# A change to a kernel

A Trainium2 kernel in raw Bass. Each change is traced through the code before it is run; then its result is given, and at the end why.

## The inputs

From the reference program:

~~~python
D_MODEL = 1024
BATCH = 1
SEQ = 256
DEPTH = 2
D_FF = 2816
RWKV_HEADS = 8
RWKV_HEAD_DIM = 64
RWKV_WIDTH = RWKV_HEADS * RWKV_HEAD_DIM
RWKV_DECAY_RANK = 32
RWKV_A_RANK = 32
RWKV_GATE_RANK = 96
MLSTM_HEADS = 4
MLSTM_HEAD_DIM = 128
MLSTM_WIDTH = MLSTM_HEADS * MLSTM_HEAD_DIM
MLSTM_CONV = 4
MLSTM_CHUNK = 128
RWKV_COLS = 3 * RWKV_WIDTH + RWKV_DECAY_RANK + RWKV_A_RANK + RWKV_GATE_RANK
MLSTM_COLS = 4 * MLSTM_WIDTH + 2 * MLSTM_HEADS
GATE_COLS = 2 * D_MODEL
N_IN = RWKV_COLS + MLSTM_COLS + GATE_COLS
RMS_EPS = 1e-6
RWKV_GN_EPS = 64e-5
MLSTM_NORM_EPS = 1e-5
L2_EPS = 1e-12
kernel_name = 'hybrid_rwkv7_mlstm_macaron_adaln'
~~~

The reference program's inputs, by name, type and shape:

~~~text
x: float32 [1, 256, 1024]
c: float32 [1, 1024]
ada_w: float32 [2, 1024, 9216]
ada_b: float32 [2, 9216]
norm_g: float32 [2, 3, 1024]
ffn_w_in: float32 [2, 2, 1024, 5632]
ffn_w_out: float32 [2, 2, 2816, 1024]
mix_w_in: float32 [2, 1024, 5800]
rwkv_mu: float32 [2, 1696]
rwkv_w0: float32 [2, 512]
rwkv_w_up: float32 [2, 32, 512]
rwkv_a0: float32 [2, 512]
rwkv_a_up: float32 [2, 32, 512]
rwkv_g_up: float32 [2, 96, 512]
rwkv_k_k: float32 [2, 512]
rwkv_k_a: float32 [2, 512]
rwkv_r_k: float32 [2, 8, 64]
rwkv_ln_g: float32 [2, 512]
rwkv_ln_b: float32 [2, 512]
mlstm_conv_w: float32 [2, 4, 1024]
mlstm_conv_b: float32 [2, 1024]
mlstm_gate_b: float32 [2, 8]
mlstm_ln_g: float32 [2, 512]
branch_w_rwkv: float32 [2, 512, 1024]
branch_w_mlstm: float32 [2, 512, 1024]
mix_w_out: float32 [2, 1024, 1024]
final_g: float32 [1024]
~~~

## The kernel

This version passes the check below. Parts that the changes do not touch are left out, as marked.

~~~python
from contextlib import ExitStack
import numpy as np
import concourse.bass as bass
from concourse import mybir
F32 = mybir.dt.float32
ALU = mybir.AluOpType
ACT = mybir.ActivationFunctionType
AXX = mybir.AxisListType.X
P = 128
D = 1024
KT = D // P
T = 256
TT = T // P
DEPTH = 2
FF = 2816
NC = FF // P
PAIRS_FF = NC // 2
STEPS = PAIRS_FF + 1
RING_CELLS = 12
SLOT = 3 * D
FULLS = 8
END_BANKS = (1, 2, 3, 7)
RW = 512
NH = 4
C_WA = 3 * RW
C_G = C_WA + 64
C_Q = C_G + 96
C_K = C_Q + 512
C_V = C_K + 512
C_O = C_V + 512
C_IF = C_O + 512
C_GR = C_IF + 8
C_GM = C_GR + D
PROJ = [
    [(0, 256, 0), (512, 128, 256)],
    [(C_WA, 64, 0), (C_IF, 4, 64), (C_IF + 4, 4, 96), (C_G, 96, 128), (640, 128, 224)],
    [(768, 256, 0), (256, 128, 256)],
    [(384, 128, 0), (1024, 256, 128)],
    [(1280, 256, 0), (C_Q, 128, 256)],
    [(C_Q + 128, 384, 0)],
    [(C_K, 384, 0)],
    [(C_K + 384, 128, 0), (C_V, 256, 128)],
    [(C_V + 256, 256, 0), (C_O, 128, 256)],
    [(C_O + 128, 384, 0)],
]
WIDE = [max(at + w for _, w, at in block) for block in PROJ]
N_PROJ = len(PROJ)
U_GATES = NC + N_PROJ
U_BRANCH = U_GATES + KT
U_OUT = U_BRANCH + 4
# ... lines 51 to 57 stand in the diff
    last, places, held, had = [-1] * RING_CELLS, [], [], []
    def oldest(size, withheld):
        starts = [c for c in range(0, RING_CELLS, size) if not set(range(c, c + size)) & withheld]
        return min(starts, key=lambda c: max(last[c:c + size]))
    withheld = set()
    for u in range(DEPTH * USES):
        if u % USES == HELD_FROM:
            c = oldest(3, set())
            held.append(c)
            had.append(max(last[c:c + 3]))
            withheld = set(range(c, c + 3))
        if u % USES == HELD_TO:
            withheld = set()
        size = CELLS[u % USES]
        c = oldest(size, withheld)
        places.append((c, max(last[c:c + size])))
        last[c:c + size] = [u] * size
    return places, held, had
RING, HELD, HELD_BEFORE = ring_places()
PAIRS = (("k 1", 2, 0, (2, 0), (2, 128)), ("q 1", 0, 1, (5, 128), (5, 256)), ("mk 0", 2, 0, (6, 0), (6, 128)),
         ("mk 1", 0, 1, (6, 256), (7, 0)),
         ("gates 0", 0, 0, 0, None),
         ("gates 1", 2, 1, 1, None))
PAIR_NAMES = [pair[0] for pair in PAIRS]
def pair_before(label, buffers):
    i, at = PAIR_NAMES.index(label), 2 if buffers else 1
    return next((PAIR_NAMES[n] for n in reversed(range(i)) if PAIRS[n][at] == PAIRS[i][at]), None)
def pair_uses(label):
    _, _, _, top, bottom = PAIRS[PAIR_NAMES.index(label)]
    return [U_GATES + top] if bottom is None else [NC + b for b in sorted({top[0], bottom[0]})]
GATE_PLACES = (("num", 5), ("n", 8), ("a", 8), ("b", 8), ("c", 8), ("d", 8), ("e", 8), ("f", 9), ("h", 7),
               ("i", 4), ("j", 5), ("k", 5), ("tail", 13))
GATE_BANK = (2, 3, 6, 7, 6, 7, 6, 7)
def gate_steps(place):
    first = 32
    for name, n in GATE_PLACES:
        if name == place:
            return range(first, first + n)
        first += n
BLOCK = 512
WIDE_BLOCK = 1024
UNITS = 4
def ada_blocks(l, half):
    if half == 0:
        return [(l, 2 * D + n * WIDE_BLOCK) for n in range(2 if l else 0, 6)]
    return [(l, 8 * D)] + [(l + 1, n * WIDE_BLOCK) for n in range(4) if l + 1 < DEPTH]
ROW_TILES = 6
SUMS_BEFORE = {}
for _l in range(DEPTH):
    for _half in range(2):
        for _p in range(1, PAIRS_FF):
            SUMS_BEFORE[_l, _half, "up", _p] = len(SUMS_BEFORE)
        for _p in range(PAIRS_FF):
            SUMS_BEFORE[_l, _half, "down", _p] = len(SUMS_BEFORE)
T_BATCHES = ((0, 3), (3, 7), (7, 10), (10, 11))
ADA_BEFORE = {}
for _l in range(DEPTH):
    for _half in range(2):
        ADA_BEFORE[_l, _half] = sum(len(ada_blocks(l, h)) for l in range(DEPTH) for h in range(2)
                                    if (l, h) < (_l, _half))
ADA_PLACES = [("up", s, 1.0 if s == 1 else 1.9) for s in range(1, STEPS - 2)] + \
    [("down", p, 0.6 if p in (0, 3) else 1.1) for p in range(8)]
def units_at(l, half, kind, i):
    n, total = UNITS * len(ada_blocks(l, half)), sum(w for _, _, w in ADA_PLACES)
    before, done = 0.0, []
    for k, j, w in ADA_PLACES:
        if (k, j) == (kind, i):
            done = [int(n * b / total + 0.5) for b in (before, before + w)]
        before += w
    return range(*done) if done else range(0)
DECAY = float(np.exp(-0.5))
RMS_EPS = 1e-6
GN_EPS = 64e-5
ML_EPS = 1e-5
L2_EPS = 1e-12
NEG = -1e30
R_ADA, R_NORM, ROWS_A = 0, 72, 96
RB_MU, RB_MUWA, RB_MUG, RB_W0, RB_A0, RB_KK, RB_KA, RB_RK, RB_LNG, RB_LNB = 0, 12, 13, 14, 18, 22, 26, 30, 34, 38
RB_CW, RB_CB, RB_MLG, RB_BI, ROWS_B = 42, 74, 82, 86, 87
N_PARAM_DMAS = 20
class Steps:
    def __init__(self, name, numbers, sem):
        self.name, self.sem = name, sem
        self.known = numbers.get(name)
        self.numbers = numbers
        self.count = 0
        self.layer = None
        self.labels = {}
    def step(self, label=None, layer=None):
        self.count += 1
        if label is not None:
            key = (self.layer if layer is None else layer, label)
            assert key not in self.labels, key
            self.labels[key] = self.count
        return self.sem, 1
    def close(self):
        self.numbers[self.name] = self.labels
    def at(self, l, label):
        if self.known is None:
            return self.sem, 1
        return self.sem, self.known[(l, label)]
    def last(self, l=None):
        return self.sem, self.count
def trunk(nc, numbers, x_in, c_in, ada_w, ada_b, norm_g, ffn_w_in, ffn_w_out, mix_w_in, rwkv_mu, rwkv_w0,
          rwkv_w_up, rwkv_a0, rwkv_a_up, rwkv_g_up, rwkv_k_k, rwkv_k_a, rwkv_r_k, rwkv_ln_g, rwkv_ln_b,
          conv_w, conv_b, gate_b, mlstm_ln_g, branch_r, branch_m, w_out, final_g, out):
    with ExitStack() as ctx:
        def sb(name, shape):
            return ctx.enter_context(nc.sbuf_tensor(name, shape, F32))
        def sem(name):
            return ctx.enter_context(nc.semaphore(name))
        def view(flat, *shape):
            names = "abcd"[:len(shape)]
            return flat.rearrange("p (" + " ".join(names) + ") -> p " + " ".join(names),
                                  **dict(zip(names, shape)))
# ... lines 173 to 222 left out
        t_sums = view(y_both[:, :, :].rearrange("p a b -> p (a b)"), 4, 4, P)
        def carve(*shape):
            size = int(np.prod(shape))
            flat = arena[:, taken[0]:taken[0] + size]
            taken[0] += size
            assert taken[0] <= 16128, taken[0]
            return view(flat, *shape)
        w_sums = carve(2, 4, 4, 2 * P)
        hidT = carve(NC, T)
        t_first = carve(3, 4, P)
        t_last = carve(4, P)
        parts = [raw[:, 4 * q:4 * q + 4, 1:T + 1] for q in range(2)]
        sil = raw[:, 8:12, 1:T + 1]
        out_parts = raw[:, 0:8, 1:P + 1]
        d_sums = view(arena[:, 4096:8192], 2, 4, 4, P)
        t_hid = [t_first[:, p] for p in range(3)] + [t_sums[:, n] for n in range(4)] + \
            [t_first[:, p] for p in range(3)] + [t_last]
        y_r, y_m = y_both[:, 0:4, :], y_both[:, 4:8, :]
        def group_set(flat):
            return (view(flat[:, 0:1024], 2, TT, 2, P), view(flat[:, 1024:1536], 2, T),
                    view(flat[:, 1536:2048], 2, T), view(flat[:, 2048:3072], 2, 2, T))
        taken[0] = 0
        set_0 = carve(3072)
        v_tm = carve(4, TT, P)
        b_tm = carve(4, TT, P)
        region = taken[0]
        k_tm = carve(4, TT, P)
        az = carve(16, P)
        chain = taken[0]
        taken[0] = region
        layer_sets = [[group_set(set_0), group_set(ring[:, 1024 * held:1024 * held + SLOT])] for held in HELD]
        conv_in = carve(8, T + 3)
        qk_flat = carve(8 * T)
        rows_m = carve(6, T)
        wk = carve(4, P)
        c_aug = carve(NH, 129)
        q_in = carve(4, P)
        prep = taken[0]
        v_aug = carve(TT, NH, 129)
        sig_o = carve(4, T)
        e_t = carve(8, P)
        qk = view(qk_flat, 8, T)
        taken[0] = prep
        sw, cum, aa, kk, kp, d_neg = (carve(2, T) for n in range(6))
        taken[0] = chain
        mrb = carve(16, 64)
        o64 = carve(16, 32)
        mk = carve(16, P)
        xf = carve(16, 64)
        small = taken[0]
        px = carve(2, 16, 32)
        pt, xt, o32 = (carve(16, 32) for n in range(3))
        taken[0] = small
        uz = carve(16, P)
        h_s = carve(12, 64)
        qt = view(set_0[:, 1024:2048], 8, P)
        gt_s = view(set_0[:, 2048:2560], 8, 64)
        s_s = view(set_0[:, 2560:3072], 8, 64)
        diag = view(o64.rearrange("p a b -> p (a b)"), 8, 64)
        y_squares = view(mrb.rearrange("p a b -> p (a b)"), 2, 8, 64)
        ada_first = view(arena[:, 2048:2048 + 6 * 4 * BLOCK], 6, 4, BLOCK)
        out_sums = view(arena[:, 6144:6144 + 3 * 2048], 3, 4, 4, P)
        merged_sums = view(arena[:, 3072:5120], 4, 4, P)
        final_diag = view(raw[:, :, :].rearrange("p a b -> p (a b)")[:, 0:D], KT, P)
        scaled = view(arena[:, 0:KT * (T + 1)], KT, T + 1)
        quarters = view(xn[:, :, :].rearrange("p a b -> p (a b)"), 2, 4, 2, P)
        in_sums = view(ada_stage[:, :, :, :].rearrange("p a b c -> p (a b c)"), 2, 4, 4, P)
        in_t_sums = view(arena[:, 3072:5120], 4, 4, P)
        in_parts = view(xn[:, 1, 0:5 * P], 5, P)
        gate_parts = view(xn[:, 0, 0:4 * P], 4, P)
        shift_tmp = view(xn[:, 0, 0:512], 2, T)
        y_tmp = layer_sets[0][0][2]
        branch_gates = view(ada_stage[:, :, :, :].rearrange("p a b c -> p (a b c)"), KT, 2, T)
        merged = view(xn[:, :, :].rearrange("p a b -> p (a b)"), KT, T)
        yn_r = xn[:, :, 0:512]
        yn_m = xn[:, :, 512:1024]
        ps = ctx.enter_context(nc.psum_tensor("ps", [P, 8, 512], F32))
        def quad(b):
            return view(ps[:, b, :], 4, P)
        def duo(b):
# ... lines 303 to 308 stand in the diff
        ada_done = sem("ada_done")
        c_full = sem("c_full")
        x_full = sem("x_full")
        g_full = sem("g_full")
        params_full = sem("params_full")
        stored = sem("stored")
        gu_ready = sem("gu_ready")
        sil_ready = sem("sil_ready")
        hid_ready = sem("hid_ready")
        w_summed = sem("w_summed")
        t_summed = sem("t_summed")
        h_summed = sem("h_summed")
        x_products = sem("x_products")
        z_products = sem("z_products")
        x_copied = sem("x_copied")
        z_copied = sem("z_copied")
        parts_ready = sem("parts_ready")
        PE = Steps("pe_done", numbers, sem("pe_done"))
        DV = Steps("dve_done", numbers, sem("dve_done"))
        AC = Steps("act_done", numbers, sem("act_done"))
        PO = Steps("pool_done", numbers, sem("pool_done"))
        def slot(l, use, size=SLOT):
            at = 1024 * RING[l * USES + use][0]
            return ring[:, at:at + size]
        def full_of(l, use):
            return slot_full[(l * USES + use) % FULLS]
        def t_sums_done(l, name):
            return 4 * (1 + [(None, "start"), (0, "mixer"), (0, "half 1"), (1, "mixer")].index((l, name)))
        def landed(l, use):
            u = l * USES + use
            return full_of(l, use), 16 * sum(FILL[n % USES] for n in range(u % FULLS, u + 1, FULLS))
        def tile_weights(l, place):
            b, at = place
            return view(slot(l, NC + b, 8 * WIDE[b]), 8, WIDE[b])[:, :, at:at + P]
        def pair_weights(l, label):
            _, _, _, top, bottom = PAIRS[PAIR_NAMES.index(label)]
            if bottom is None:
                w = view(slot(l, U_GATES + top, 2048), 2, 8, P)
                return w[:, 0], w[:, 1]
            return tile_weights(l, top), tile_weights(l, bottom)
        def parts_of(label):
            if label == "gates 0":
                return gate_parts, gate_parts[:, 3, :]
            if label == "gates 1":
                return in_parts, in_parts[:, 3, :]
            return in_parts, in_parts[:, 3 + PAIR_NAMES.index(label) % 2, :]
        def up_use(half, p):
            return half * (NC + N_MIX) + p
        def down_use(half, p):
            return half * (NC + N_MIX) + PAIRS_FF + p
        def up_banks(p):
            return (0, 1, 2) if p % 2 else (4, 5, 6)
        def pairs_before(l, half, p):
            return (2 * l + half) * (PAIRS_FF - 1) + p - 1
        def up_weights(l, half, p):
            return view(slot(l, up_use(half, p), 4096), 8, 2, 2 * P)
        def down_weights(l, half, p):
            return view(slot(l, down_use(half, p), 2048), 2, 2, 4, P)
        def steps_before(l, half):
            return (2 * l + half) * STEPS
        def first_rows(col, n):
            return ada_w[0, n * 512:n * 512 + 512, col:col + BLOCK].rearrange("(k p) n -> p k n", p=P)
        def unit_rows(l, col, n):
            return ada_w[l, n * 256:n * 256 + 256, col:col + WIDE_BLOCK].rearrange("(k p) n -> p k n", p=P)
        def wide_stage(v):
            return view(ada_stage[:, v % 2].rearrange("p a b -> p (a b)"), 2, WIDE_BLOCK)
        def t_hid_done(l, half, p):
            batch = next(n for n, (_, end) in enumerate(T_BATCHES) if p < end)
            return 4 * ((2 * l + half) * len(T_BATCHES) + batch + 1)
# ... lines 378 to 383 stand in the diff
                if before >= 0:
                    sp.wait_ge(slot_free, before + 1)
                waited[0] = max(waited[0], before + 1)
                assert u < FULLS or waited[0] >= u - FULLS + 1, u
            def ffn(l, half):
                win = ffn_w_in[l:l + 1, half, :, :].rearrange("a (k p) (g n) -> p (a k) g n", p=P, g=2)
                for p in range(PAIRS_FF):
                    use, col = up_use(half, p), 2 * P * p
                    room(l, use)
                    rows = slice(KT // 2 if l == half == p == 0 else 0, KT)
                    for g in range(2):
                        sp.dma_start(up_weights(l, half, p)[:, rows, g, :], win[:, rows, g, col:col + 2 * P])\
                          .then_inc(full_of(l, use), 16)
                for p in range(PAIRS_FF):
                    use, row = down_use(half, p), 2 * P * p
                    room(l, use)
                    sp.dma_start(view(slot(l, use, 2048), 2, D),
                                 ffn_w_out[l:l + 1, half, row:row + 2 * P, :].rearrange("a (c p) n -> p (a c) n", p=P))\
                      .then_inc(full_of(l, use), 16)
            sp.dma_start(rows_c[:, :], c_in.rearrange("a (k p) -> (a k) p", p=P)).then_inc(c_full, 16)
            sp.dma_start(xn[:, :, :], x_in.rearrange("b (t p) d -> p (b t) d", p=P)).then_inc(x_full, 16)
            for u in (4, 5, 2, 3, 6, 7):
                sp.dma_start(ada_first[:, u - 2], first_rows(u // 2 * BLOCK, u % 2))\
                  .then_inc(first_full[u - 2], 16)
                if u == 5:
                    win = ffn_w_in[0:1, 0, :, :].rearrange("a (k p) (g n) -> p (a k) g n", p=P, g=2)
                    for g in range(2):
                        sp.dma_start(up_weights(0, 0, 0)[:, 0:KT // 2, g, :], win[:, 0:KT // 2, g, 0:2 * P])\
                          .then_inc(half_full, 16)
            for l in range(DEPTH):
                ll = bass.ds(l, 1)
                ffn(l, 0)
                win = mix_w_in[ll, :, :].rearrange("a (k p) n -> p (a k) n", p=P)
                for b, pieces in enumerate(PROJ):
                    use = NC + b
                    room(l, use)
                    dst = view(slot(l, use, 8 * WIDE[b]), 8, WIDE[b])
# ... lines 421 to 441 stand in the diff
                    sp.dma_start(view(slot(l, use, 2048), 8, 256),
                                 w_out[ll, :, n * 256:n * 256 + 256].rearrange("a (k p) n -> p (a k) n", p=P))\
                      .then_inc(full_of(l, use), 16)
                ffn(l, 1)
            for t in range(TT):
                for n in range(2):
                    sp.wait_ge(*(AC if n else DV).at("end", f"out {t} {n}"))
                    sp.dma_start(out[0, t * P:t * P + P, n * 512:n * 512 + 512], xn[:, t, n * 512:n * 512 + 512])\
                      .then_inc(stored, 16)
            sp.wait_ge(stored, TT * 2 * 16)
        @block.gpsimd
        def _(po):
            def fill(tile, value, label=None):
                if PO.last(None)[1]:
                    po.wait_ge(*PO.last(None))
                po.memset(tile, value).then_inc(*PO.step(label))
            def keep(tile, op, base, pattern, cm, other, label=None):
                po.wait_ge(*PO.last(None))
                po.affine_select(out=tile, in_=tile, compare_op=op, fill=other, base=base,
                                 pattern=pattern, channel_multiplier=cm).then_inc(*PO.step(label))
            for u in range(2):
                po.dma_start(ada_stage[:, u], first_rows(0, u)).then_inc(ada_full[u], 16)
            fill(ident[:, :], 0.0)
            keep(ident[:, :], ALU.not_equal, 0, [[-1, P]], 1, 1.0, "ident")
            fill(ones[:, :], 1.0, "ones")
            for n, value in enumerate((RMS_EPS, GN_EPS, ML_EPS, float(np.log(2.0 ** 8)))):
                fill(eps[:, n:n + 1], value, "eps" if n == 3 else None)
            fill(spread[:, :], 0.0)
            for q in range(4):
                keep(spread[:, :], ALU.not_equal, -32 * q, [[-1, 32]], 1, 1.0, "spread" if q == 3 else None)
            fill(rows_b[:, :], 0.0, "rows_b")
            fill(cols_m[:, :], 0.0)
            fill(raw[:, :, 0:1], 0.0)
            fill(raw_wa[:, 0:1], 0.0)
            fill(raw_g[:, 0:1], 0.0)
            fill(reset[:, :], 1.0)
            keep(view(reset[:, :], 4, 64), ALU.is_gt, 0, [[0, 4], [1, 64]], 0, 0.0)
            fill(headsum[:, :], 1.0)
            keep(headsum[:, 64:128], ALU.is_ge, -64, [[0, 64]], 1, 0.0)
            keep(headsum[:, 0:64], ALU.is_ge, 63, [[0, 64]], -1, 0.0)
            fill(ident2[:, :], 0.0)
            keep(ident2[:, :], ALU.not_equal, 0, [[-1, 64]], 1, 1.0)
            keep(ident2[:, :], ALU.not_equal, -64, [[-1, 64]], 1, 1.0)
            po.wait_ge(*PO.last(None))
            po.tensor_tensor(view(quarters_of[:, :], NH, 32), ident[:, 64:68].unsqueeze(2).broadcast_to([P, NH, 32]),
                             ident[:, 96:100].unsqueeze(2).broadcast_to([P, NH, 32]), ALU.add).then_inc(*PO.step())
            fill(neg_mask[:, :], 0.0)
            keep(neg_mask[:, :], ALU.is_ge, 0, [[1, P]], -1, NEG)
            def diagonal_blocks(tile, size):
                v = view(tile, P // size, size)
                keep(v, ALU.is_ge, 0, [[-size, P // size], [0, size]], 1, 0.0)
                keep(v, ALU.is_ge, size - 1, [[size, P // size], [0, size]], -1, 0.0)
            def of_chunks(tile):
                for c in range(2):
                    po.wait_ge(*PO.last(None))
                    rows = slice(64 * c, 64 * c + 64)
                    po.tensor_copy(tile[rows, :], full[rows, rows]).then_inc(*PO.step())
            def of_blocks(tile):
                for r in range(4):
                    po.wait_ge(*PO.last(None))
                    rows = slice(32 * r, 32 * r + 32)
                    po.tensor_copy(tile[rows, :], full[rows, rows]).then_inc(*PO.step())
            full = y_r[:, 0, 0:P]
            for n, first in enumerate((0, 1, 0)):
                fill(full, 1.0)
                keep(full, ALU.is_ge, -first, [[1, P]], -1, 0.0)
                diagonal_blocks(full, 64)
                of_chunks(mask_t[:, n, :])
            for n, size in enumerate((16, 32)):
                fill(full, 1.0)
                keep(full, ALU.is_ge, -1, [[-1, P]], 1, 0.0)
                diagonal_blocks(full, size)
                of_blocks(mask_n[:, n, :])
            po.wait_ge(*PO.last(None))
            po.tensor_tensor(mask_n[:, 1, :], mask_n[:, 1, :], mask_n[:, 0, :], ALU.subtract)\
              .then_inc(*PO.step("constants"))
            for l in range(DEPTH):
                for half in range(2):
                    if half:
                        po.wait_ge(*PE.at(l, "num"))
                        po.memset(xf[32:64, :, 0:32], 0.0).then_inc(*PO.step())
                        po.memset(xf[96:128, :, 0:32], 0.0).then_inc(*PO.step(f"xf {l}"))
                    for n, (layer, col) in enumerate(ada_blocks(l, half)):
                        for h in range(UNITS):
                            v = ADA_BEFORE[l, half] * UNITS + n * UNITS + h
                            po.wait_ge(ada_done, 4 * (v + 1) if v < 2 else 16 + 2 * (v - 1))
                            if v == 0:
                                po.wait_ge(*landed(0, up_use(0, 1)))
                            if half and n == 0:
                                po.wait_ge(*DV.at(l, "merge 3"))
                            po.dma_start(wide_stage(v), unit_rows(layer, col, h)).then_inc(ada_full[v % 2], 16)
            PO.close()
        @block.scalar
        def _(ac):
# ... lines 536 to 559 left out
            def ffn(l, half, before):
                nc.scalar.preload_act_table(ACT.Silu)
                for s in range(STEPS):
# ... lines 563 to 570 left out
                    if s == 0 and before[1] != "start":
# ... lines 572 to 574 left out
                        continue
                    if s == 1 and before[1] != "start":
# ... lines 577 to 579 left out
                        continue
                    if s < 2:
                        ac.wait_ge(gu_ready, n + 1)
                        nc.scalar.activation(sil[:, s, :], ps[:, 4 + s, 0:256], ACT.Silu).then_inc(sil_ready, 1)
                        continue
                    i, (bank_x, _, bank_z), part = pairs_before(l, half, p), up_banks(p), parts[p % 2]
                    ac.wait_ge(x_products, 3 * i + 1)
                    nc.scalar.activation(part[:, 0, :], ps[:, bank_x, 0:256], ACT.Copy).then_inc(x_copied, 1)
# ... lines 588 to 590 left out
                    nc.scalar.activation(part[:, 1, :], ps[:, bank_x, 0:256], ACT.Copy).then_inc(x_copied, 1)
                    ac.wait_ge(z_products, 2 * i + 1)
                    nc.scalar.activation(part[:, 2, :], ps[:, bank_z, 0:256], ACT.Copy).then_inc(z_copied, 1)
                    ac.wait_ge(x_products, 3 * i + 3)
                    nc.scalar.activation(part[:, 3, :], ps[:, bank_x, 0:256], ACT.Copy).then_inc(x_copied, 1)
# ... lines 596 to 601 left out
            def params_of(l, first=0, end=N_PARAM_DMAS):
                def rows(src):
                    return src.rearrange("a (r p) -> (a r) p", p=P)
                ll = slice(l, l + 1)
                params = (
                    (rows_a[R_ADA:R_ADA + 72, :], rows(ada_b[ll, :])),
                    (rows_a[R_NORM:R_NORM + 24, :], norm_g[ll, :, :].rearrange("a n (r p) -> (a n r) p", p=P)),
                    (rows_b[RB_MU:RB_MU + 12, :], rows(rwkv_mu[ll, 0:C_WA])),
                    (rows_b[RB_MUWA:RB_MUWA + 1, 0:64], rwkv_mu[ll, C_WA:C_G]),
                    (rows_b[RB_MUG:RB_MUG + 1, 0:96], rwkv_mu[ll, C_G:C_Q]),
                    (rows_b[RB_W0:RB_W0 + 4, :], rows(rwkv_w0[ll, :])),
                    (rows_b[RB_A0:RB_A0 + 4, :], rows(rwkv_a0[ll, :])),
                    (rows_b[RB_KK:RB_KK + 4, :], rows(rwkv_k_k[ll, :])),
                    (rows_b[RB_KA:RB_KA + 4, :], rows(rwkv_k_a[ll, :])),
                    (rows_b[RB_RK:RB_RK + 4, :], rwkv_r_k[ll, :, :].rearrange("a (r h) n -> (a r) (h n)", h=2)),
                    (rows_b[RB_LNG:RB_LNG + 4, :], rows(rwkv_ln_g[ll, :])),
                    (rows_b[RB_LNB:RB_LNB + 4, :], rows(rwkv_ln_b[ll, :])),
                    (rows_b[RB_CW:RB_CW + 32, :], conv_w[ll, :, :].rearrange("a w (r p) -> (a w r) p", p=P)),
                    (rows_b[RB_CB:RB_CB + 8, :], rows(conv_b[ll, :])),
                    (rows_b[RB_MLG:RB_MLG + 4, :], rows(mlstm_ln_g[ll, :])),
                    (rows_b[RB_BI:RB_BI + 1, 64:68], gate_b[ll, 0:4]),
                    (rows_b[RB_BI:RB_BI + 1, 96:100], gate_b[ll, 4:8]),
                    (up_wa[0:32, :], rwkv_w_up[ll, :, :].rearrange("a r n -> (a r) n")),
                    (up_wa[32:64, :], rwkv_a_up[ll, :, :].rearrange("a r n -> (a r) n")),
                    (up_g[:, :], rwkv_g_up[ll, :, :].rearrange("a r n -> (a r) n")),
# ... lines 627 to 645 left out
            for l in range(DEPTH):
# ... lines 647 to 664 left out
                def gates(place):
                    for s in gate_steps(place):
                        if s % 16 == 15:
                            ct = s // 16
                            ac.wait_ge(*PE.at(l, f"gates {ct}"))
                            act(branch_gates[:, ct], duo(GATE_BANK[ct]), ACT.Sigmoid, f"gates {ct}")
                def sigmoids(g):
                    ac.wait_ge(*PE.at(l, f"up w {g}"))
                    ac.wait_ge(*PE.at(l, f"up {g}"))
                    for n, (dst, rows) in enumerate(((sw, RB_W0), (aa, RB_A0))):
# ... lines 675 to 752 left out
                for ct in range(2):
                    ac.wait_ge(*DV.at(l, f"gates {ct}"))
                    act(branch_gates[:, ct], branch_gates[:, ct], ACT.Sigmoid, f"gates {ct}")
# ... lines 756 to 840 left out
        def _(dv):
# ... lines 842 to 881 left out
            def modulated(l, name):
# ... lines 883 to 885 left out
                for b in range(1, 4):
                    two, k = slice(2 * b, 2 * b + 2), 2 * b + 1
# ... lines 888 to 893 left out
            def squares(l, name):
                for b in range(2):
                    two = slice(2 * b, 2 * b + 2)
# ... lines 897 to 913 left out
            def ffn_up(l, half, before):
                for s in range(STEPS):
                    n, p = steps_before(l, half) + s, s - 1
                    if s < 2:
# ... lines 918 to 938 left out
                        continue
                    dst = hidT[:, 2 * p:2 * p + 2, :]
                    i, (bank_x, bank_w, bank_z), part = pairs_before(l, half, p), up_banks(p), parts[p % 2]
                    dv.wait_ge(x_copied, 3 * i + 3)
                    dv.wait_ge(z_copied, i + 1)
                    free(V.tensor_tensor(part[:, 0, :], part[:, 0, :], ps[:, bank_w, 0:256], ALU.add))
                    free(V.tensor_tensor(part[:, 2, :], part[:, 2, :], part[:, 3, :], ALU.add))
                    dv.wait_ge(z_products, 2 * i + 2)
                    V.tensor_tensor(part[:, 1, :], part[:, 1, :], ps[:, bank_z, 0:256], ALU.add).then_inc(parts_ready, 1)
# ... lines 948 to 955 left out
                    free(V.tensor_tensor(dst[:, :, 0:P], part[:, 0, :].rearrange("p (c n) -> p c n", c=2),
                                         ps[:, bank_x, 0:256].rearrange("p (c n) -> p c n", c=2), ALU.mult))
                    V.tensor_tensor(dst[:, :, P:T], part[:, 1, :].rearrange("p (c n) -> p c n", c=2),
                                    part[:, 2, :].rearrange("p (c n) -> p c n", c=2), ALU.mult).then_inc(hid_ready, 1)
# ... lines 960 to 996 left out
            def residual(l, half, name):
# ... lines 998 to 1007 left out
                def added(k, part, t, label=None):
                    new = x[:, k, t]
                    free(V.scalar_tensor_tensor(new, part, gate_c[:, k:k + 1], new, ALU.mult, ALU.add), label)
                for k in range(4, KT):
                    added(k, quarters[:, 1, k - 4].rearrange("p t n -> p (t n)"), slice(0, T))
                dv.wait_ge(*PE.at(l, f"P2 {half}"))
                link(l, V.tensor_tensor(c11, c11, quad(4), ALU.add))
                for k in range(4):
                    added(k, quarters[:, 0, k].rearrange("p t n -> p (t n)"), slice(0, T))
                dv.wait_ge(*PE.at(l, f"sums read {half} {PAIRS_FF - 1}"))
                dv.wait_ge(*DV.last(l))
                for k in range(4):
                    added(k, quad(5)[:, k, :], slice(P, T), f"x {name} {k // 2}" if k % 2 else None)
                dv.wait_ge(*PE.at(l, f"P4 {half}"))
                for k in range(4, KT):
                    added(k, quad(6)[:, k - 4, :], slice(0, P), f"x {name} {k // 2}" if k % 2 else None)
# ... lines 1024 to 1037 left out
            def weight_sums(l, half, p, late):
# ... lines 1039 to 1044 left out
                if not late:
                    dv.wait_ge(*landed(l, up_use(half, p)))
# ... lines 1047 to 1053 left out
            def down_sums(l, half, p):
# ... lines 1055 to 1058 left out
                dv.wait_ge(*landed(l, down_use(half, p)))
# ... lines 1060 to 1114 left out
            def half_factors(n):
                some, scales = slice(4 * n, 4 * n + 4), slice(8 + 4 * n, 12 + 4 * n)
# ... lines 1117 to 1126 left out
            def first_normed(b):
                two = slice(2 * b, 2 * b + 2)
# ... lines 1129 to 1131 left out
            for u, stage, full in ((0, ada_stage[:, 0], ada_full[0]), (1, ada_stage[:, 1], ada_full[1]),
                                   (2, ada_first[:, 0], first_full[0]), (3, ada_first[:, 1], first_full[1])):
                acc = ada_acc[:, u // 2, :]
                dv.wait_ge(full, 16)
# ... lines 1136 to 1163 left out
            for l in range(DEPTH):
# ... lines 1165 to 1210 left out
                def pair_sums(label):
# ... lines 1212 to 1214 left out
                    for use in pair_uses(label):
                        dv.wait_ge(*landed(l, use))
# ... lines 1217 to 1233 left out
                def gate_rows():
                    dv.wait_ge(*AC.at(l, "ln f"))
                    link(l, V.scalar_tensor_tensor(R[:, lf, :], R[:, fp, :], 0.0, R[:, fa, :], ALU.min, ALU.subtract))
                    for c in range(2):
                        w = slice(c * P, c * P + P)
# ... lines 1239 to 1249 left out
                def prep_first(g):
                    pair = slice(2 * g, 2 * g + 2)
# ... lines 1252 to 1273 left out
                def prep_last(g):
                    ar, bt, kt, hats = sets[g]
                    pair = slice(2 * g, 2 * g + 2)
# ... lines 1277 to 1380 left out
                for ct in range(2):
                    pair(f"gates {ct}", lambda i, ct=ct: branch_gates[:, ct, i, :])
# ... lines 1383 to 1399 left out
                def flipped(label, dst, source):
                    free(V.transpose(flat(dst), flat(source)), label)
# ... lines 1402 to 1404 left out
                def power(label):
                    dv.wait_ge(*PE.at(l, label))
                    for g in (1, 0):
                        part = px[:, 1, 8 * g:8 * g + 8]
                        if not g:
                            dv.wait_ge(*AC.at(l, f"{label} 0"))
                        free(V.tensor_tensor(part, part, view(ps[:, 2 + g, :], 8, 64)[:, :, 32:64], ALU.add), f"{label} {g}")
# ... lines 1412 to 1438 left out
                for r in range(4):
                    rows, at = slice(32 * r, 32 * r + 32), 32 * (r % 2)
# ... lines 1441 to 1491 left out
                def out_weight_sums(p):
                    use = U_OUT + p
                    w = view(slot(l, use, 2048), 8, 2, P)
                    a11, a12, a21, a22 = (w[:, k:k + 4, g, :] for g in range(2) for k in (0, 4))
                    s1, s2, s3, s4 = (out_sums[:, p, n] for n in range(4))
                    dv.wait_ge(*landed(l, use))
# ... lines 1498 to 1502 left out
                for j in range(4):
                    part = branch_gates[:, 2 * j:2 * j + 2, 1, :]
                    dv.wait_ge(*AC.at(l, f"gates {2 * j + 1}"))
                    dv.wait_ge(*PE.at(l, f"branch m {j}"))
                    free(V.tensor_tensor(part, part, duo(4 + j), ALU.mult), f"branch m {j}")
                out_weight_sums(0)
                for j in range(4):
                    two = slice(2 * j, 2 * j + 2)
                    part = branch_gates[:, two, 0, :]
                    dv.wait_ge(*PE.at(l, f"branch r {j}"))
                    link(l, V.tensor_tensor(part, part, duo(4 + j), ALU.mult))
                    link(l, V.tensor_tensor(merged[:, two, :], part, branch_gates[:, two, 1, :], ALU.add), f"merge {j}")
# ... lines 1515 to 1523 left out
                for p in range(3):
# ... lines 1525 to 1535 left out
                    for i, halves in enumerate((out_parts[:, 0:7:6, :], out_parts[:, 4:6, :])):
# ... lines 1537 to 1563 left out
        def _(pe):
# ... lines 1565 to 1575 left out
            def ahead(l, name, w0, w1, w2):
                pe.wait_ge(*DV.at(l, f"factors {name}"))
                for n, w in enumerate((w0, w1, w2)):
# ... lines 1579 to 1605 left out
            def ffn(l, half, name, before):
# ... lines 1607 to 1612 left out
                def up(s):
                    w = up_weights(l, half, 0)
                    if s == 0:
                        pe.wait_ge(*landed(l, up_use(half, 0)))
# ... lines 1617 to 1628 left out
                def up_pair(p):
# ... lines 1630 to 1636 left out
                    pe.wait_ge(*landed(l, up_use(half, p)))
# ... lines 1638 to 1673 left out
                def down_product(number, p):
# ... lines 1675 to 1681 left out
                    if number == 1:
                        pe.wait_ge(*landed(l, down_use(half, p)))
# ... lines 1684 to 1770 left out
            for l in range(DEPTH):
# ... lines 1772 to 1775 left out
                def block_of(b):
                    use = NC + b
                    pe.wait_ge(*landed(l, use))
                    return view(slot(l, use, 8 * WIDE[b]), 8, WIDE[b])
                def product(out_, w, cols, tokens=None, after=False):
                    for k in range(KT):
                        if after:
                            hT_ready(l, "half 0", k)
                        if tokens is None:
                            last = mm(out_, w[:, k, cols], hT[:, k, :], start=(k == 0), stop=(k == KT - 1))
                        else:
                            last = mm(out_, hT[:, k, tokens], w[:, k, cols], start=(k == 0), stop=(k == KT - 1))
# ... lines 1788 to 1791 left out
                def tile(bank, n, w, at, rows=P, label=None, after=False):
                    last = product(ps[0:rows, bank, n * 256:n * 256 + 256], w, slice(at, at + rows), after=after)
                    if label is not None:
                        last.then_inc(*PE.step(label))
                def pair(label, begin=True, end=True):
                    _, bank, buffer, _, _ = PAIRS[PAIR_NAMES.index(label)]
                    for use in pair_uses(label):
                        pe.wait_ge(*landed(l, use))
# ... lines 1800 to 1827 left out
                def gates(place):
                    for s in gate_steps(place):
                        ct, half, k = s // 16, s // 8 % 2, s % 8
                        use = U_GATES + ct
                        if s % 16 == 0:
                            pe.wait_ge(*landed(l, use))
                            pe.wait_ge(*(AC.at(l, f"gates {ct - 2}") if ct >= 4 else
                                         DV.at(l, "num read")))
                        w = view(slot(l, use, 2048), 2, 8, P)[:, half]
                        last = mm(duo(GATE_BANK[ct])[:, half, :], w[:, k, :], hT[:, k, :], start=(k == 0),
# ... lines 1838 to 1841 left out
                        if s % 16 == 15:
                            last.then_inc(*PE.step(f"gates {ct}"))
                            owed[0] = True
                def r_up(g):
                    for q in range(2):
                        p = 2 * g + q
                        for n, rows in enumerate((slice(0, 32), slice(32, 64))):
# ... lines 1849 to 1875 left out
                for bank, rows in ((5, slice(64, 68)), (4, slice(96, 100))):
# ... lines 1877 to 1922 left out
                def values(half, at, *tiles):
                    for t in tiles:
                        last = product(ps[:, 2 + t, half * 256:half * 256 + 256], w, slice(at, at + 256),
                                       slice(t * P, t * P + P))
# ... lines 1927 to 1934 left out
                for h in range(NH):
                    rows = slice(32 * h, 32 * h + 32)
# ... lines 1937 to 1940 left out
                for n, (row, c) in enumerate(((c_, 0), (c_, 1), (en, 0), (en, 1), (wi, 0))):
# ... lines 1942 to 1985 left out
                for ct in range(2):
                    pair(f"gates {ct}")
                    owed[0] = True
                gates("num")
                chunks = [slice(64 * c, 64 * c + 64) for c in range(2)]
# ... lines 1991 to 1997 left out
                heads = [(q, t, h, slice(64 * h, 64 * h + 64)) for q in range(4) for t in range(TT) for h in range(2)]
                quarter = [slice(32 * r, 32 * r + 32) for r in range(4)]
                def home(c, h):
                    return chunks[(c + h) % 2]
                def turned(name):
                    source = {"v": lambda q, t: raw[:, 8 + q, 1 + t * P:1 + t * P + P],
                              "b": lambda q, t: sets[q // 2][3][:, 0, q % 2, t * P:t * P + P],
                              "k": lambda q, t: sets[q // 2][3][:, 1, q % 2, t * P:t * P + P]}[name]
                    for q in range(4):
                        for t in range(TT):
                            at = 64 * (2 * q + t)
                            for h, hh in enumerate(chunks):
                                last = nc.tensor.transpose(ps[:, h, at:at + 64], source(q, t)[hh], ident[hh, hh])
# ... lines 2011 to 2025 left out
                for q, t, h, hh in heads:
                    ar, bt, kt, hats = sets[q // 2]
                    at = 64 * (2 * q + t)
                    for r, rows in enumerate(quarter):
# ... lines 2030 to 2109 left out
                for n, banks in enumerate(((3, 1), (2, 0))):
# ... lines 2111 to 2127 left out
                for q in range(4):
                    for t in range(TT):
                        for n in range(2):
                            for h, hh in enumerate(chunks):
# ... lines 2132 to 2148 left out
                def chain_step(c):
                    for q in range(4):
                        for h in range(2):
                            hh = slice(64 * h, 64 * h + 64)
# ... lines 2153 to 2160 left out
                for q in range(4):
                    for t in range(TT):
                        for n in range(2):
                            for h, hh in enumerate(chunks):
# ... lines 2165 to 2193 left out
                def branch(n, j, y, label):
                    use = U_BRANCH + 2 * n + j // 2
                    if j % 2 == 0:
                        pe.wait_ge(*landed(l, use))
                    w = view(slot(l, use, 2048), 4, 512)
# ... lines 2199 to 2221 left out
                def out_pair(p):
                    w = view(slot(l, U_OUT + p, 2048), 8, 2, P)
# ... lines 2224 to 2237 left out
                for p in range(3):
                    both, a11, a12, a22, s1, s2, s3, s4 = out_pair(p)
                    pe.wait_ge(*landed(l, U_OUT + p))
# ... lines 2241 to 2264 left out
                w = view(slot(l, U_OUT + 3, 2048), 8, 256)
                pe.wait_ge(*landed(l, U_OUT + 3))
# ... lines 2267 to 2311 left out
~~~

## The check

Each version is built for the chip and then run in the instruction-level simulator with its race detector on. The run must end, and the outputs must be finite and agree with the reference within bounds. A version can fail by a data race, a semaphore race, a deadlock, NaN or inf, wrong values, a read of memory that it has not written, or a refusal by the build. The simulator fills memory that was never written with NaN and refuses most reads of bytes that still belong to an earlier tile.

## Change 1, to the kernel above

~~~diff
--- before.py
+++ after.py
@@ -51,7 +51,8 @@
 N_MIX = N_PROJ + KT + 4 + 4
 USES = NC + N_MIX + NC
 FFN_FILL, FFN_CELLS = [2] * PAIRS_FF + [1] * PAIRS_FF, [4] * PAIRS_FF + [2] * PAIRS_FF
-FILL = FFN_FILL + [len(b) for b in PROJ] + [2] * KT + [1] * 4 + [1] * 4 + FFN_FILL
+PIECES, LANES, PACED_BRANCH = 8, 3, 2
+FILL = FFN_FILL + [len(b) for b in PROJ] + [1] * KT + [1] * 4 + [1] * 4 + FFN_FILL
 CELLS = FFN_CELLS + [3] * (N_PROJ + KT + 4) + [2] * 4 + FFN_CELLS
 HELD_FROM, HELD_TO = NC + 4, U_BRANCH + 2
 def ring_places():
@@ -303,6 +304,7 @@
             return view(ps[:, b, :], 2, T)
         slot_full = [sem(f"slot_full{s}") for s in range(FULLS)]
         slot_free = sem("slot_free")
+        lane_full = [sem(f"lane_full{n}") for n in range(LANES)]
         ada_full = [sem(f"ada_full{s}") for s in range(2)]
         first_full = [sem(f"first_full{s}") for s in range(6)]
         half_full = sem("half_full")
@@ -378,6 +380,7 @@
         block = ctx.enter_context(nc.Block())
         @block.sync
         def _(sp):
+            in_lane = [0] * LANES
             waited = [0]
             def room(l, use):
                 u, before = l * USES + use, RING[l * USES + use][1]
@@ -421,21 +424,37 @@
                     for col, width, at in pieces:
                         sp.dma_start(dst[:, :, at:at + width], win[:, :, col:col + width])\
                           .then_inc(full_of(l, use), 16)
+                def piece(n, use, dst, source):
+                    if n == PIECES - 1:
+                        for lane, count in zip(lane_full, in_lane):
+                            sp.wait_ge(lane, 16 * count)
+                        sp.dma_start(dst, source).then_inc(full_of(l, use), 16)
+                        return
+                    lane = n % LANES
+                    if n >= LANES:
+                        sp.wait_ge(lane_full[lane], 16 * in_lane[lane])
+                    sp.dma_start(dst, source).then_inc(lane_full[lane], 16)
+                    in_lane[lane] += 1
                 for ct in range(KT):
                     use = U_GATES + ct
                     room(l, use)
-                    for n, col in enumerate((C_GR, C_GM)):
-                        sp.dma_start(view(slot(l, use, 2048), 2, 8, P)[:, n],
-                                     win[:, :, col + ct * P:col + ct * P + P]).then_inc(full_of(l, use), 16)
+                    for n in range(PIECES):
+                        col, k = (C_GR, C_GM)[n % 2] + ct * P, slice(n // 2 * 2, n // 2 * 2 + 2)
+                        piece(n, use, view(slot(l, use, 2048), 2, 8, P)[:, n % 2, k], win[:, k, col:col + P])
                 for n in range(4):
                     use = U_BRANCH + n
                     cols = slice(n % 2 * 512, n % 2 * 512 + 512)
                     room(l, use)
                     if use == HELD_TO:
                         sp.wait_ge(*DV.at(l, "qt"))
-                    sp.dma_start(view(slot(l, use, 2048), 4, 512),
-                                 (branch_m, branch_r)[n // 2][ll, :, cols].rearrange("a (k p) n -> p (a k) n", p=P))\
-                      .then_inc(full_of(l, use), 16)
+                    dst = view(slot(l, use, 2048), 4, 512)
+                    source = (branch_m, branch_r)[n // 2][ll, :, cols].rearrange("a (k p) n -> p (a k) n", p=P)
+                    if n >= PACED_BRANCH:
+                        sp.dma_start(dst, source).then_inc(full_of(l, use), 16)
+                        continue
+                    for i in range(PIECES):
+                        k, part = i // 2, slice(i % 2 * 256, i % 2 * 256 + 256)
+                        piece(i, use, dst[:, k:k + 1, part], source[:, k:k + 1, part])
                 for n in range(4):
                     use = U_OUT + n
                     room(l, use)
~~~

### Trace

1. Hunks in order.
- Constants: `PIECES, LANES, PACED_BRANCH = 8, 3, 2` are added. The eight gate uses in `FILL` fall from 2 to 1. `CELLS`, and so `RING`, is untouched.
- Semaphores: three new ones, `lane_full0` to `lane_full2`.
- Sync block: `in_lane = [0] * LANES` is created outside the layer loop.
- Helper `piece`, then the gate loads: two DMAs per use become eight.
- Branch loads: uses `U_BRANCH` and `U_BRANCH+1` become eight DMAs each; the other two keep one DMA.

2. Fill counts. `landed` returns `16 * sum(FILL[n % USES] for n in range(u % FULLS, u + 1, FULLS))`. A gate use now adds 1. In `piece`, only n = 7 does `.then_inc(full_of(l, use), 16)`; n = 0 to 6 increment a lane. That is one increment of 16 per gate use, which matches. A branch use had `[1] * 4`: the paced ones increment once at i = 7, the unpaced ones once directly. `PROJ` uses still increment once per piece, as `len(b)` says, and the output and ffn fills are untouched. Numbers: NC = 22, N_PROJ = 10, U_GATES = 32, U_BRANCH = 40, U_OUT = 44, N_MIX = 26, USES = 70. Use 32 is on semaphore 0, and its prefix sum covers 0, 8, 16, 24, 32 = 2+2+1+1+1 = 7, so the wait is for 112. The issued increments are 2 (use 0), 2 (use 8), 1 (use 16), `len(PROJ[2])` = 2 for use 24, and 1. Correction: use 24 is `PROJ[2]` with two pieces, so both sides are 2+2+1+2+1 = 8, or 128. They agree. Use 0 of layer 0 issues its halves to `half_full` separately, as before, and still adds two to its full semaphore.

3. Lane arithmetic, first use (ct = 0, l = 0). Pieces 0, 1, 2 go to lanes 0, 1, 2 without a wait; `in_lane` becomes [1,1,1]. Piece 3: lane 0, waits 16, issues, count 2. Piece 4: lane 1, waits 16, count 2. Piece 5: lane 2, waits 16, count 2. Piece 6: lane 0, waits 32, count 3. Piece 7 waits for 48, 32 and 32 and then issues to the slot semaphore. Every wait equals the total issued so far on that lane, so it is satisfiable.

4. Can two DMAs be in flight on one lane, so that partial increments of a later one meet the wait for an earlier one? The DMA page of the Trainium skill warns of exactly this: two DMAs sharing a semaphore can fill each other's count. Inside a use, a lane's next DMA is issued only after the full count of its predecessor. Across uses, pieces 0 to 2 skip the wait, but piece 7 of the previous paced use has drained all three lanes. For ct = 1 the start is [3,2,2] with values 48, 32, 32 already reached; piece 3 waits for lane 0 at 64 = 16 * 4, and pieces 4 and 5 wait at 48. The last paced use is U_BRANCH+1 of layer 1, the 20th: the counts end at 60, 40, 40, so the largest value is 960. `in_lane` persists over layers, so no count restarts while the semaphore stands high. One increment source per wait holds throughout.

5. Does a consumer that sees the full semaphore also see pieces 0 to 6? Issue order on the sync queue is not relied on, because completion is not FIFO. Here the final piece is issued after `sp.wait_ge(lane, 16 * count)` for all lanes, each at its full count. Its own +16 comes after its own data. So `pe.wait_ge(*landed(l, use))` and `dv.wait_ge(*landed(l, use))` on gate uses imply all eight pieces by a semaphore chain. For gates 0 and 1, both readers, `pair_sums` and `pair`, iterate `pair_uses`, which gives `U_GATES + top`. For ct = 2 and up, `gates(place)` waits at s % 16 == 0, before any k is read. `branch` waits at j % 2 == 0 with use `U_BRANCH + 2n + j // 2`. Each is a whole-use wait, so no reader depends on the former halves separately.

6. Overwriting the previous tenant. `room(l, use)` precedes the piece loop and waits `slot_free` for `before + 1`; pieces follow it on the same sequencer, and DMA waits happen on that issuing sequencer. All eight writes stay in the 2048-element view of the slot, as before. The held cells: `withheld` is lifted at `HELD_TO` = 42, which is n = 2 and unpaced; its `DV.at(l, "qt")` wait still precedes its DMA. Paced uses 40 and 41 are placed outside the held cells by `ring_places`, whose inputs `CELLS`, `HELD_FROM` and `HELD_TO` keep their values.

7. Reuse of the slot semaphore. Could use u increment while use u-8 is unfinished? `room` asserts `waited[0] >= u - FULLS + 1`, and neither that number nor the placement has moved. Fewer increments in flight on a gate use's semaphore only simplify the case.

8. Coverage of the data. Gates: n = 0 gives C_GR and k 0:2; n = 1 gives C_GM and k 0:2; n = 2 C_GR 2:4; n = 7 C_GM 6:8. Two gates by four slices cover [2, 8, P]. The expression `(C_GR, C_GM)[n % 2] + ct * P, slice(...)` parses as a pair, so `col` includes the offset. Destination `[:, n % 2, k]` is [128, 2, 128] and source `win[:, k, col:col + P]` is the same. At ct = 7, C_GM + 896 + 128 ends at C_GM + 1024, the end of the columns. Branch: i = 0 to 7 gives rows 0,0,1,1,2,2,3,3 with columns 0:256 and 256:512 of a source that is already 512 wide; both sides are [128, 1, 256].

9. Names and operand legality. The inner branch loop uses `i`, leaving `n` for the next trip. `piece` binds its own `n` and `lane`, and mutates `in_lane` in place, so no nonlocal binding is missing. `win` is the mixer view in scope at call time, since `ffn(l, 1)` has its own local `win`. The DMAs are plain fp32 copies from sync, with 128 partitions leading and contiguous runs of 512 or 1024 bytes; nothing casts or transposes, and descriptor counts are small. Slicing the merged `(a k)` dimension has a of size 1; `ffn` slices such a view by rows too, although its layer index is a plain slice. The basic slice rules support it.

10. Can the sync queue stall for ever? The new waits are only on DMAs already issued, and those depend on no engine. Readers of earlier slots are freed by earlier DMAs already on their way. Later loads are delayed but no wait cycle is added. The gpsimd and scalar queues use their own semaphores. Three more semaphores join roughly forty printed ones, against the hardware's 256.

11. Weighing. No fault was found. The riskiest new access is a read by PE or DVE of pieces 0 to 6, which do not touch the slot semaphore; the line that closes it is `sp.wait_ge(lane, 16 * count)` over all lanes before the eighth piece. Omitted lines could use `FILL` otherwise, but the printed waits on loaded slots go through `landed`. The forecast is that the version passes.

Verdict before the run: it passes the check (chance of passing: 94 in 100).

### Result

The version passed the check. It also gave the right result on a Trainium2 chip.

## Why change 1 passed

A near version failed with a semaphore race:

~~~text
SemaphoreRace: SP (I-149) waits for semaphore $100 slot_full0 >= 128, which can be met by SP (I-145) (incremented it to 128) and also by SP (I-147) (incremented it to 160): on hardware the wait may pass after either.
~~~

From that version to this one:

~~~diff
--- before.py
+++ after.py
@@ -52,6 +52,6 @@
 USES = NC + N_MIX + NC
 FFN_FILL, FFN_CELLS = [2] * PAIRS_FF + [1] * PAIRS_FF, [4] * PAIRS_FF + [2] * PAIRS_FF
-PIECES, IN_FLIGHT = 8, 3
-FILL = FFN_FILL + [len(b) for b in PROJ] + [PIECES] * KT + [PIECES] * 2 + [1] * 2 + [1] * 4 + FFN_FILL
+PIECES, LANES, PACED_BRANCH = 8, 3, 2
+FILL = FFN_FILL + [len(b) for b in PROJ] + [1] * KT + [1] * 4 + [1] * 4 + FFN_FILL
 CELLS = FFN_CELLS + [3] * (N_PROJ + KT + 4) + [2] * 4 + FFN_CELLS
 HELD_FROM, HELD_TO = NC + 4, U_BRANCH + 2
@@ -305,4 +305,5 @@
         slot_full = [sem(f"slot_full{s}") for s in range(FULLS)]
         slot_free = sem("slot_free")
+        lane_full = [sem(f"lane_full{n}") for n in range(LANES)]
         ada_full = [sem(f"ada_full{s}") for s in range(2)]
         first_full = [sem(f"first_full{s}") for s in range(6)]
@@ -380,4 +381,5 @@
         @block.sync
         def _(sp):
+            in_lane = [0] * LANES
             waited = [0]
             def room(l, use):
@@ -423,8 +425,15 @@
                         sp.dma_start(dst[:, :, at:at + width], win[:, :, col:col + width])\
                           .then_inc(full_of(l, use), 16)
-                def paced(use, n):
-                    full, all_landed = landed(l, use)
-                    if n >= IN_FLIGHT:
-                        sp.wait_ge(full, all_landed - 16 * (PIECES - 1 - n + IN_FLIGHT))
+                def piece(n, use, dst, source):
+                    if n == PIECES - 1:
+                        for lane, count in zip(lane_full, in_lane):
+                            sp.wait_ge(lane, 16 * count)
+                        sp.dma_start(dst, source).then_inc(full_of(l, use), 16)
+                        return
+                    lane = n % LANES
+                    if n >= LANES:
+                        sp.wait_ge(lane_full[lane], 16 * in_lane[lane])
+                    sp.dma_start(dst, source).then_inc(lane_full[lane], 16)
+                    in_lane[lane] += 1
                 for ct in range(KT):
                     use = U_GATES + ct
@@ -432,7 +441,5 @@
                     for n in range(PIECES):
                         col, k = (C_GR, C_GM)[n % 2] + ct * P, slice(n // 2 * 2, n // 2 * 2 + 2)
-                        paced(use, n)
-                        sp.dma_start(view(slot(l, use, 2048), 2, 8, P)[:, n % 2, k],
-                                     win[:, k, col:col + P]).then_inc(full_of(l, use), 16)
+                        piece(n, use, view(slot(l, use, 2048), 2, 8, P)[:, n % 2, k], win[:, k, col:col + P])
                 for n in range(4):
                     use = U_BRANCH + n
@@ -443,11 +450,10 @@
                     dst = view(slot(l, use, 2048), 4, 512)
                     source = (branch_m, branch_r)[n // 2][ll, :, cols].rearrange("a (k p) n -> p (a k) n", p=P)
-                    if FILL[use] == 1:
+                    if n >= PACED_BRANCH:
                         sp.dma_start(dst, source).then_inc(full_of(l, use), 16)
                         continue
                     for i in range(PIECES):
                         k, part = i // 2, slice(i % 2 * 256, i % 2 * 256 + 256)
-                        paced(use, i)
-                        sp.dma_start(dst[:, k:k + 1, part], source[:, k:k + 1, part]).then_inc(full_of(l, use), 16)
+                        piece(i, use, dst[:, k:k + 1, part], source[:, k:k + 1, part])
                 for n in range(4):
                     use = U_OUT + n
~~~

The easiest place to break is pacing with several DMAs in flight. The rule, from the message and the DMA page: a DMA's semaphore rises as its engines finish, so a wait must not be reachable through the partial increments of a second DMA that are ordered neither after the wait nor after the increments that the wait counts.

In the near version all eight pieces incremented the slot's semaphore. For gate use 32, `landed` gave 16 * (2+2+1+2+8) = 240, so at n = 3 `paced` waited for 240 - 16*7 = 128. Earlier uses account for 112. Pieces 0, 1 and 2 bring the count to 128, 144 and 160, so I-145 and I-147 are likely pieces 0 and 2. The wait meant piece 0, but piece 2's increments could help meet it.

Here piece n below 7 uses `lane_full[n % LANES]`, and `sp.wait_ge(lane_full[lane], 16 * in_lane[lane])` runs before that lane's next DMA, so a lane holds one DMA in flight. Piece 7 first waits on every lane at `16 * count`; only then does it issue and increment the slot's semaphore. A gate use therefore adds one fill, as `[1] * KT` says, and a reader's `landed` wait implies all eight pieces. The same drain lets pieces 0 to 2 of the next paced use start without a wait.

The trace in hindsight. Steps 4 and 5 decided it: one DMA in flight per lane, and a drain of all lanes before the piece that readers wait for. The 7 fills (112) in step 2 are corrected there to 2+2+1+2+1 = 8, or 128. Recounted: 20 paced uses give lane counts 60, 40 and 40, at most 960; the printed semaphores number 39, plus three. Step 11's doubt about other uses of `FILL` in left-out lines is settled for the check by the pass. The separate chip result was right as well.

To carry over. When a change paces DMAs with several in flight, check for each intermediate wait whether a later DMA's increments, ordered neither after the wait nor after the increments that it counts, could help meet its value. If pieces signal elsewhere than the semaphore readers wait on, check that the readers' wait implies those pieces too, as here, where the last piece is issued only after all the others have reached their full counts.
